# Where the layer-0 output projection of the first token tile is computed, and where its weight loads are awaited

A Trainium2 kernel in raw Bass, reviewed for correctness before it was run.

## The reference

~~~python
import math
import jax, jax.numpy as jnp
from jax import lax
import numpy as np
D_MODEL = 1024
BATCH = 1
SEQ = 512
DEPTH = 2
DEC_BATCH = 8
DEC_SEQ = 1
PAST_LEN = 2048
PAGE_SIZE = 128
N_A = DEPTH // 2
N_B = DEPTH - N_A
MIX_W = D_MODEL
MEM_W = D_MODEL // 4
TOK_W = MIX_W - MEM_W
H_A = 6
DH_A = TOK_W // H_A
H_B = 6
DV_B = TOK_W // H_B
DQK_B = DV_B // 2
H_M = 4
DH_M = MEM_W // H_M
N_MEM = 256
CHUNK = 128
Q_BLOCK = 128
N_GROUPS = 4
EXP_PER_GROUP = 4
N_EXPERTS = N_GROUPS * EXP_PER_GROUP
TOP_K_IN_GROUP = 2
D_EXPERT = D_MODEL // 4
ALPHA = (2.0 * DEPTH) ** 0.25
BETA = (8.0 * DEPTH) ** -0.25
LN_EPS = 1e-5
F32 = jnp.float32
A_SPLITS = (TOK_W, TOK_W, TOK_W, TOK_W, H_A, H_A, MEM_W)
B_SPLITS = (2 * H_B * DQK_B, MEM_W)
KV_SPLITS = (2 * H_B * DQK_B, H_B * DV_B)
A_IN = sum(A_SPLITS)
B_IN = sum(B_SPLITS)
KV_W = sum(KV_SPLITS)
kernel_name = 'yoco_mlstm_diffattn_hmoe_step'
def split_cols(a, sizes):
    return jnp.split(a, np.cumsum(sizes)[:-1].tolist(), axis=-1)
def layer_norm(x, g, b):
    xf = x.astype(F32)
    mu = jnp.mean(xf, axis=-1, keepdims=True)
    var = jnp.mean(jnp.square(xf - mu), axis=-1, keepdims=True)
    return ((xf - mu) * lax.rsqrt(var + LN_EPS)).astype(x.dtype) * g + b
def mlstm_chunk(state, inp):
    C, n, m = state
    q, k, v, ig, lf = inp
    L = q.shape[1]
    F = jnp.cumsum(lf, axis=1)
    src = ig - F
    logD = F[:, :, None, :] + src[:, None, :, :]
    causal = jnp.tril(jnp.ones((L, L), bool))
    logD = jnp.where(causal[None, :, :, None], logD, -jnp.inf)
    log_prev = F + m[:, None, :]
    m_t = jnp.maximum(log_prev, jnp.max(logD, axis=2))
    Dm = jnp.exp(logD - m_t[:, :, None, :])
    prev_scale = jnp.exp(log_prev - m_t)
    qk = jnp.einsum('bthd,bshd->btsh', q, k) * Dm
    num = jnp.einsum('btsh,bshd->bthd', qk, v) + prev_scale[..., None] * jnp.einsum('bthk,bhkv->bthv', q, C)
    den = jnp.sum(qk, axis=2) + prev_scale * jnp.einsum('bthk,bhk->bth', q, n)
    h = num / jnp.maximum(jnp.abs(den), jnp.exp(-m_t))[..., None]
    m_L = m_t[:, -1]
    w_src = jnp.exp(F[:, -1:, :] + src - m_L[:, None, :])
    c_scale = jnp.exp(F[:, -1] + m - m_L)
    C_new = c_scale[..., None, None] * C + jnp.einsum('bsh,bshk,bshv->bhkv', w_src, k, v)
    n_new = c_scale[..., None] * n + jnp.einsum('bsh,bshk->bhk', w_src, k)
    return (C_new, n_new, m_L), h
def mixer_a(x, w_in, b_i, b_f, state):
    B, T, _ = x.shape
    q, k, v, o, ig, fg, mq = split_cols(x @ w_in, A_SPLITS)
    q = q.reshape(B, T, H_A, DH_A).astype(F32)
    k = k.reshape(B, T, H_A, DH_A).astype(F32) * DH_A ** -0.5
    v = v.reshape(B, T, H_A, DH_A).astype(F32)
    ig = (ig + b_i).astype(F32)
    lf = jax.nn.log_sigmoid((fg + b_f).astype(F32))
    L = CHUNK if T % CHUNK == 0 else T
    nc = T // L
    def to_chunks(a):
        return jnp.moveaxis(a.reshape((B, nc, L) + a.shape[2:]), 1, 0)
    init = tuple(s.astype(F32) for s in state)
    final, h = lax.scan(mlstm_chunk, init, (to_chunks(q), to_chunks(k), to_chunks(v), to_chunks(ig), to_chunks(lf)))
    h = jnp.moveaxis(h, 0, 1).reshape(B, T, TOK_W)
    tok = (jax.nn.sigmoid(o.astype(F32)) * h).astype(x.dtype)
    return tok, mq, final
def memory_kv(mem, w_mem_kv):
    kv = jnp.einsum('bnd,ldc->lbnc', mem, w_mem_kv)
    k, v = jnp.split(kv, 2, axis=-1)
    shp = kv.shape[:3] + (H_M, DH_M)
    return k.reshape(shp), v.reshape(shp)
def mem_attention(mq, mem_k, mem_v):
    B, T, _ = mq.shape
    q = mq.reshape(B, T, H_M, DH_M)
    s = jnp.einsum('bthd,bmhd->bhtm', q, mem_k).astype(F32) * DH_M ** -0.5
    p = jax.nn.softmax(s, axis=-1).astype(mem_v.dtype)
    return jnp.einsum('bhtm,bmhd->bthd', p, mem_v).reshape(B, T, MEM_W)
def shared_kv(x, w_kv):
    B, T, _ = x.shape
    k, v = split_cols(x @ w_kv, KV_SPLITS)
    return k.reshape(B, T, 2, H_B, DQK_B), v.reshape(B, T, H_B, DV_B)
def diff_attn_prompt(q12, k12, v, lam):
    B, T = q12.shape[:2]
    nb = T // Q_BLOCK
    kpos = jnp.arange(T)
    def block(i):
        start = i * Q_BLOCK
        qb = lax.dynamic_slice_in_dim(q12, start, Q_BLOCK, axis=1)
        s = jnp.einsum('bqmhd,bkmhd->bmhqk', qb, k12).astype(F32) * DQK_B ** -0.5
        qpos = start + jnp.arange(Q_BLOCK)
        s = jnp.where(kpos[None, :] <= qpos[:, None], s, -jnp.inf)
        p = jax.nn.softmax(s, axis=-1)
        w = (p[:, 0] - lam * p[:, 1]).astype(v.dtype)
        return jnp.einsum('bhqk,bkhd->bqhd', w, v)
    o = lax.map(block, jnp.arange(nb))
    return jnp.moveaxis(o, 0, 1).reshape(B, T, H_B, DV_B)
def diff_attn_sample(q12, k12_new, v_new, k12_past, v_past, lam):
    T = q12.shape[1]
    P = k12_past.shape[1]
    sc = DQK_B ** -0.5
    s_past = jnp.einsum('bqmhd,bkmhd->bmhqk', q12, k12_past).astype(F32) * sc
    s_new = jnp.einsum('bqmhd,bkmhd->bmhqk', q12, k12_new).astype(F32) * sc
    s_new = jnp.where(jnp.tril(jnp.ones((T, T), bool)), s_new, -jnp.inf)
    p = jax.nn.softmax(jnp.concatenate([s_past, s_new], axis=-1), axis=-1)
    w = (p[:, 0] - lam * p[:, 1]).astype(v_new.dtype)
    return (jnp.einsum('bhqk,bkhd->bqhd', w[..., :P], v_past)
            + jnp.einsum('bhqk,bkhd->bqhd', w[..., P:], v_new))
def diff_lambda_init(li):
    return 0.8 - 0.6 * math.exp(-0.3 * li)
def mixer_b(x, w_in, lam_qk, g_sub, lam_init, attend):
    B, T, _ = x.shape
    q12, mq = split_cols(x @ w_in, B_SPLITS)
    q12 = q12.reshape(B, T, 2, H_B, DQK_B)
    lp = lam_qk.astype(F32)
    lam = jnp.exp(jnp.sum(lp[0] * lp[1])) - jnp.exp(jnp.sum(lp[2] * lp[3])) + lam_init
    o = attend(q12, lam).astype(F32)
    o = o * lax.rsqrt(jnp.mean(jnp.square(o), axis=-1, keepdims=True) + LN_EPS) * g_sub.astype(F32)
    o = (o * (1.0 - lam_init)).astype(x.dtype).reshape(B, T, TOK_W)
    return o, mq
def hier_moe(x, w_group, b_group, w_router, b_router, w1, w3, w2):
    shp = x.shape
    xt = x.reshape(-1, shp[-1])
    lg = (xt @ w_group + b_group).astype(F32)
    g = jnp.argmax(lg, axis=-1)
    p_g = jnp.take_along_axis(jax.nn.softmax(lg, axis=-1), g[:, None], axis=1)
    le = (xt @ w_router + b_router).astype(F32).reshape(-1, N_GROUPS, EXP_PER_GROUP)
    le_g = jnp.take_along_axis(le, g[:, None, None], axis=1)[:, 0]
    vals, idx = lax.top_k(le_g, TOP_K_IN_GROUP)
    wk = jax.nn.softmax(vals, axis=-1) * p_g
    eid = g[:, None] * EXP_PER_GROUP + idx
    combine = jnp.sum(jax.nn.one_hot(eid, N_EXPERTS, dtype=F32) * wk[..., None], axis=1)
    h = jax.nn.silu(jnp.einsum('nd,edf->nef', xt, w1)) * jnp.einsum('nd,edf->nef', xt, w3)
    y = jnp.einsum('nef,efd->nd', h * combine[..., None].astype(h.dtype), w2)
    return y.reshape(shp)
def layer_tail(x, tok, mq, mem_k, mem_v, li, P):
    m = mem_attention(mq, mem_k, mem_v).astype(tok.dtype)
    mix = jnp.concatenate([tok, m], axis=-1) @ P['w_out'][li]
    x = layer_norm(ALPHA * x + mix, P['ln_mix_g'][li], P['ln_mix_b'][li])
    ffn = hier_moe(x, P['w_group'][li], P['b_group'][li], P['w_router'][li], P['b_router'][li],
                   P['w_e1'][li], P['w_e3'][li], P['w_e2'][li])
    return layer_norm(ALPHA * x + ffn, P['ln_ffn_g'][li], P['ln_ffn_b'][li])
def trunk(x, mem_k, mem_v, a_state, make_attend, P):
    C_all, n_all, m_all = a_state
    new_C, new_n, new_m = [], [], []
    k_sh, v_sh, attend = None, None, None
    for li in range(DEPTH):
        if li < N_A:
            tok, mq, (C, n, m) = mixer_a(x, P['w_in_a'][li], P['b_igate'][li], P['b_fgate'][li],
                                         (C_all[li], n_all[li], m_all[li]))
            new_C.append(C)
            new_n.append(n)
            new_m.append(m)
        else:
            if li == N_A:
                k_sh, v_sh = shared_kv(x, P['w_kv_shared'])
                attend = make_attend(k_sh, v_sh)
            j = li - N_A
            tok, mq = mixer_b(x, P['w_in_b'][j], P['lambda_qk'][j], P['subln_g'][j], diff_lambda_init(li), attend)
        x = layer_tail(x, tok, mq, mem_k[li], mem_v[li], li, P)
    return x, jnp.stack(new_C), jnp.stack(new_n), jnp.stack(new_m), k_sh, v_sh
def setup_inputs(seed: int = 0) -> dict:
    key = jax.random.key(seed)
    ks = jax.random.split(key, 32)
    def nrm(i, shape, scale=1.0):
        return jax.random.normal(ks[i], shape, F32) * scale
    n_pages = PAST_LEN // PAGE_SIZE
    n_used = DEC_BATCH * n_pages
    n_phys = n_used + (n_used + 3) // 4
    page_table = jax.random.permutation(ks[0], n_phys)[:n_used].reshape(DEC_BATCH, n_pages).astype(jnp.int32)
    ds = D_MODEL ** -0.5
    w_in_a = nrm(11, (N_A, D_MODEL, A_IN), ds).at[:, :, 2 * TOK_W:3 * TOK_W].multiply(BETA)
    w_kv = nrm(17, (D_MODEL, KV_W), ds).at[:, 2 * H_B * DQK_B:].multiply(BETA)
    w_mem_kv = nrm(18, (DEPTH, D_MODEL, 2 * MEM_W), ds).at[:, :, MEM_W:].multiply(BETA)
    return {
        'x_prompt': nrm(1, (BATCH, SEQ, D_MODEL)),
        'x_sample': nrm(2, (DEC_BATCH, DEC_SEQ, D_MODEL)),
        'mem_prompt': nrm(3, (BATCH, N_MEM, D_MODEL)),
        'cache_mem_k': nrm(4, (DEPTH, DEC_BATCH, N_MEM, H_M, DH_M)),
        'cache_mem_v': nrm(5, (DEPTH, DEC_BATCH, N_MEM, H_M, DH_M), BETA),
        'state_mlstm_C': nrm(6, (N_A, DEC_BATCH, H_A, DH_A, DH_A), 0.2),
        'state_mlstm_n': nrm(7, (N_A, DEC_BATCH, H_A, DH_A), 0.2),
        'state_mlstm_m': nrm(8, (N_A, DEC_BATCH, H_A)),
        'cache_k': nrm(9, (n_phys, PAGE_SIZE, 2, H_B, DQK_B)),
        'cache_v': nrm(10, (n_phys, PAGE_SIZE, H_B, DV_B), BETA),
        'page_table': page_table,
        'w_in_a': w_in_a,
        'b_igate': nrm(12, (N_A, H_A), 0.1),
        'b_fgate': 3.0 + nrm(13, (N_A, H_A), 0.5),
        'w_in_b': nrm(14, (N_B, D_MODEL, B_IN), ds),
        'lambda_qk': nrm(15, (N_B, 4, DQK_B), 0.1),
        'subln_g': 1.0 + nrm(16, (N_B, DV_B), 0.02),
        'w_kv_shared': w_kv,
        'w_mem_kv': w_mem_kv,
        'w_out': nrm(19, (DEPTH, MIX_W, D_MODEL), MIX_W ** -0.5 * BETA),
        'ln_mix_g': 1.0 + nrm(20, (DEPTH, D_MODEL), 0.02),
        'ln_mix_b': nrm(21, (DEPTH, D_MODEL), 0.02),
        'ln_ffn_g': 1.0 + nrm(22, (DEPTH, D_MODEL), 0.02),
        'ln_ffn_b': nrm(23, (DEPTH, D_MODEL), 0.02),
        'w_group': nrm(24, (DEPTH, D_MODEL, N_GROUPS), ds),
        'b_group': nrm(25, (DEPTH, N_GROUPS), 0.01),
        'w_router': nrm(26, (DEPTH, D_MODEL, N_EXPERTS), ds),
        'b_router': nrm(27, (DEPTH, N_EXPERTS), 0.01),
        'w_e1': nrm(28, (DEPTH, N_EXPERTS, D_MODEL, D_EXPERT), ds),
        'w_e3': nrm(29, (DEPTH, N_EXPERTS, D_MODEL, D_EXPERT), ds),
        'w_e2': nrm(30, (DEPTH, N_EXPERTS, D_EXPERT, D_MODEL), D_EXPERT ** -0.5 * BETA),
    }
def reference(x_prompt, x_sample, mem_prompt, cache_mem_k, cache_mem_v, state_mlstm_C, state_mlstm_n,
              state_mlstm_m, cache_k, cache_v, page_table, w_in_a, b_igate, b_fgate, w_in_b, lambda_qk,
              subln_g, w_kv_shared, w_mem_kv, w_out, ln_mix_g, ln_mix_b, ln_ffn_g, ln_ffn_b, w_group,
              b_group, w_router, b_router, w_e1, w_e3, w_e2):
    P = {'w_in_a': w_in_a, 'b_igate': b_igate, 'b_fgate': b_fgate, 'w_in_b': w_in_b,
         'lambda_qk': lambda_qk, 'subln_g': subln_g, 'w_kv_shared': w_kv_shared, 'w_out': w_out,
         'ln_mix_g': ln_mix_g, 'ln_mix_b': ln_mix_b, 'ln_ffn_g': ln_ffn_g, 'ln_ffn_b': ln_ffn_b,
         'w_group': w_group, 'b_group': b_group, 'w_router': w_router, 'b_router': b_router,
         'w_e1': w_e1, 'w_e3': w_e3, 'w_e2': w_e2}
    Bp = x_prompt.shape[0]
    mem_k_p, mem_v_p = memory_kv(mem_prompt, w_mem_kv)
    zero_state = (jnp.zeros((N_A, Bp, H_A, DH_A, DH_A), F32), jnp.zeros((N_A, Bp, H_A, DH_A), F32),
                  jnp.zeros((N_A, Bp, H_A), F32))
    y_prompt, C_p, n_p, m_p, k_p, v_p = trunk(
        x_prompt, mem_k_p, mem_v_p, zero_state,
        lambda k, v: (lambda q, lam: diff_attn_prompt(q, k, v, lam)), P)
    Bs = x_sample.shape[0]
    n_pages = page_table.shape[1]
    k_past = cache_k[page_table].reshape((Bs, n_pages * PAGE_SIZE) + cache_k.shape[2:])
    v_past = cache_v[page_table].reshape((Bs, n_pages * PAGE_SIZE) + cache_v.shape[2:])
    y_sample, C_s, n_s, m_s, k_s, v_s = trunk(
        x_sample, cache_mem_k, cache_mem_v, (state_mlstm_C, state_mlstm_n, state_mlstm_m),
        lambda k, v: (lambda q, lam: diff_attn_sample(q, k, v, k_past, v_past, lam)), P)
    return (y_prompt, y_sample, mem_k_p, mem_v_p, C_p, n_p, m_p, k_p, v_p, C_s, n_s, m_s, k_s, v_s)
_drawn_inputs = setup_inputs
def setup_inputs(seed=0):
    import zlib
    import numpy as np
    out = dict(_drawn_inputs(seed))
    spreads = {}
    factors = {'cache_mem_k': 4.123,
     'cache_mem_v': 3.645,
     'subln_g': 17.895,
     'b_group': 5.728,
     'b_router': 18.917}
    for name, (base, spread) in spreads.items():
        noise = np.random.default_rng([zlib.crc32(name.encode()), seed]).standard_normal(out[name].shape)
        drawn = base * np.exp(spread * noise) if base else spread * noise
        out[name] = __import__('jax').numpy.asarray(drawn.astype(out[name].dtype))
    for name, factor in factors.items():
        out[name] = (out[name] * factor).astype(out[name].dtype)
    return out
~~~

## The kernel before

This version passed the check below.

Parts that the change does not touch are left out, as marked.

~~~python
from contextlib import ExitStack
import numpy as np
import concourse.bass as bass
import concourse.mybir as mybir
F32 = mybir.dt.float32
I32 = mybir.dt.int32
U32 = mybir.dt.uint32
ALU = mybir.AluOpType
ACT = mybir.ActivationFunctionType
AX = mybir.AxisListType
P = 128
D = 1024
KC = D // P
SEQ = 512
NB = 8
TOK = SEQ + NB
HALF = TOK // 2
PT = SEQ // P
NT = PT + 1
H = 6
HM = 4
DM = 64
NMEM = 256
MT = NMEM // P
TOKW = 768
QSCALE = float(P) ** -0.5
SSCALE = 64.0 ** -0.5
ALPHA = 4.0 ** 0.25
EPS = 1e-5
LAM_INIT = 0.8 - 0.6 * float(np.exp(-0.3))
NE = 16
NG = 4
FE = 256
CAP, OVR = 96, 64
OVER = 16
ZEROED = 8
CH = 32
FIXED = 4
NR = NE - FIXED
RANKS = ([(r, 4 if r == 0 else 3 if r < 7 else 2) for r in range(NR)],
         [(0, 5), (8, 1), (1, 5), (9, 1), (2, 4), (10, 1), (3, 4), (11, 1), (4, 3), (6, 2), (5, 3), (7, 2)])
CHUNKS = [[CAP // CH] * FIXED + [c for r, c in RANKS[l]] for l in range(2)]
NG = sum(CHUNKS[0]) * CH // P
assert all(sum(c) * CH == NG * P for c in CHUNKS)
ROWS0 = NG * P
ROWS = ROWS0 + OVER * OVR
WRING = 5
PAST = 2048
PAGES = PAST // P
N_PHYS = 160
RING = 4
SLAB = KC * 512
def rows(t):
    return P if t < PT else NB
ORDER = [PT] + list(range(PT))
CONSTS = {}
def _constants():
# ... lines 58 to 73 left out
    add("iota4", np.tile(np.arange(4)[None, :], (P, 5 * NT)))
    add("past", np.tile(OVR * np.arange(7)[None, :], (P, 1)))
# ... lines 76 to 81 left out
    add("places", np.tile(places.reshape(1, -1), (P, 1)))
    add("iotaov", np.tile(np.arange(OVER)[None, :], (P, 1)))
# ... lines 84 to 88 left out
    add("rank", np.tile(np.arange(CAP)[None, :] - 1000.0, (P, 1)))
    add("ids", np.stack([np.tile(np.arange(P)[:, None], (1, NT)), np.tile(P * np.arange(NT)[None, :], (P, 1))], -1).reshape(P, -1))
    return np.concatenate(parts, 1)
CONST_ARRAY = _constants()
LATER = CAP + 2 * NT
# ... lines 94 to 100 left out
def build(nc, I, O, stop=None):
    ctx = ExitStack()
    with ctx:
        def sb(name, shape, dt=F32, c=ctx):
            return c.enter_context(nc.sbuf_tensor(name, shape, dt))
        def sem(name):
            return ctx.enter_context(nc.semaphore(name))
        C = sb("C", [P, CONST_ARRAY.shape[1] - LATER])
# ... lines 109 to 112 left out
        X = sb("X", [P, NT, D])
        XT_AT = nc.sbuf_base
        XT = sb("XT", [P, KC, TOK])
        CAT_AT = nc.sbuf_base
        CAT = sb("CAT", [P, KC, TOK])
        MEMKT = sb("MEMKT", [P, 2, MT, NMEM])
        MEMV = sb("MEMV", [P, 2, MT, NMEM])
        MQ = sb("MQ", [P, MT, TOK])
        WR = sb("WR", [P, 2, KC, 20])
        NOV = sb("NOV", [P, 2], I32)
        SMALL = sb("SMALL", [P, 64])
        PG = sb("PG", [1, 4 * PAGES * 4], I32)
# ... lines 125 to 128 left out
        RANK = at("RANK", 135776, [P, LATER])
        IDS = at("IDS", 136224, [P, NT, 2], mybir.dt.bfloat16)
        W2 = at("W2", 49152, [P, 4, KC, 256])
        WOUT0 = at("WOUT0", 16384, [P, 2, KC, 512])
        PB = [ctx.enter_context(nc.psum_tensor(f"bank{i}", [P, 512], F32)) for i in range(8)]
        proj_done = sem("proj_done")
# ... lines 135 to 163 left out
        YS = nc.dram_tensor("YS", (ROWS, D), F32, kind="Internal").ap()
        lent = []
        def sem_a(name):
            lent.append(nc.alloc_semaphore(name))
            return lent[-1]
        WHR = 6
# ... lines 170 to 177 left out
        qrow_ready, qrow_out = sem_a("qrow_ready"), sem_a("qrow_out")
        wo_in = [sem_a("wo_in0"), sem_a("wo_in1")]
        cmk_in, cmv_in = sem_a("cmk_in"), sem_a("cmv_in")
        mt_act, mt_dve = sem_a("mt_act"), sem_a("mt_dve")
        xres_in, xs_in = sem("xres_in"), sem("xs_in")
        ms_ready, ms_max, ms_exp, ms_norm = sem("ms_ready"), sem("ms_max"), sem("ms_exp"), sem("ms_norm")
# ... lines 184 to 196 left out
        WH = at("WH", 0, [P, WHR, KC, 256])
        QK = at("QK", 49152, [P, 2 * H, TOK])
        V1 = at("V1", 74112, [P, NT, H, P + 1])
        SO = at("SO", 89600, [P, NT, TOKW])
        MEMT = at("MEMT", 104960, [P, KC, NMEM])
        DEC = at("DEC", 113152, [P, 1280])
        IG = at("IG", 118272, [H, TOK])
        FG = at("FG", 120352, [H, TOK])
        GC = at("GC", 122432, [H, SEQ])
        ROWM = at("ROWM", 124480, [H, SEQ])
        SRC = at("SRC", 126528, [H, SEQ])
        ROWA = at("ROWA", 128576, [H, TOK])
        DG = at("DG", 89600, [H, 3 * H * NB + PT * H])
        RC = at("RC", 130656, [P, PT, H])
        DC = at("DC", 130752, [P, PT - 1, H])
        COLS = at("COLS", 131264, [P, 2, PT, H])
        WS = at("WS", 131456, [P, PT, H])
        SBC = at("SBC", 131552, [P, 3, H, NB])
        SR = at("SR", 132128, [H, 3, NB])
        SLM = at("SLM", 132224, [H, 2, NB])
        DEN = at("DEN", 132288, [P, 2, PT])
        PR = at("PR", 132320, [P, 2, NB])
        WG = at("WG", 132384, [P, KC, 2 * H])
        SMP = at("SMP", 132768, [P, H, 5, NB])
        MB = at("MB", 133728, [P, SEQ])
        cat_all = CAT[:, :, :].rearrange("p k n -> p (k n)")
        ZERO = cat_all[:, 4 * TOK:4 * TOK + D]
        MKN = cat_all[:, H * TOK:H * TOK + 4 * NMEM].rearrange("p (l t n) -> p l t n", l=2, t=MT)[:, 0]
        CS = cat_all[:, H * TOK + 2 * NMEM:H * TOK + 2 * NMEM + (PT - 1) * (P + 1)].rearrange("p (c d) -> p c d", c=PT - 1)
        own_rows = ident.rearrange("p (j r) -> p r j", j=4)[:, 0:2, :]
        xspare = X[:, :, :].rearrange("p t d -> p (t d)")
        KW = xspare[:, 0:PT * P].rearrange("p (j d) -> p j d", j=PT)
        CN = xspare[:, 512:512 + H * (P + 1)].rearrange("p (h d) -> p h d", h=H)
        CB = xspare[:, 1536:3584].rearrange("p (s b d) -> p s b d", s=2, b=NB)
        VB = xspare[:, 3584:4608].rearrange("p (b d) -> p b d", b=NB)
        SW = xspare[:, 4608:4608 + 8 * H * NB].rearrange("p (s h b) -> p s h b", s=8, h=H)
        MROWS = nc.dram_tensor("MROWS", (H, SEQ), F32, kind="Internal").ap()
        VROWS = nc.dram_tensor("VROWS", (H, NB * P), F32, kind="Internal").ap()
        QIN = DEC[:, SEQ:2 * SEQ - P]
        QZ = DEC[:, 2 * SEQ - P:2 * SEQ - P + NB * 32].rearrange("p (b c) -> p b c", b=NB)
        QCR = DEC[:, 2 * SEQ - P + NB * 32:2 * SEQ + NB * 32]
        MX = at("MX0", 130848, [P, HM, 3, PT])
        SX = at("SX0", 131040, [P, 2, 4])
        CMV_LATE = at("CMV0", 118272, [P, NB - 2, MT, NMEM])
        qk_flat = QK[:, :, :].rearrange("p h n -> p (h n)")
        CMK_FIRST = qk_flat[:, 0:5 * MT * NMEM].rearrange("p (b m n) -> p b m n", b=5, m=MT)
        CM_KEYS = qk_flat[:, H * TOK:H * TOK + 5 * MT * NMEM].rearrange("p (b m n) -> p b m n", b=5, m=MT)
# ... lines 244 to 246 left out
        QM = x_flat[:, 2048:2560].rearrange("p (m b j) -> p m b j", m=MT, b=NB)
        PSM = x_flat[:, 2560:3072].rearrange("p (g n) -> p g n", g=2)
        PST = x_flat[:, 3072:3584]
        OM = x_flat[:, 3584:4096].rearrange("p (g n) -> p g n", g=2)
        HEAD_BANKS = [(0, 1), (3, 7), (2, 4), (5, 6)]
# ... lines 252 to 263 left out
        W_V, W_QK, W_SO = [0, 4, 8], [1, 3, 5, 7, 9, 11], [2, 6, 10]
        W_MQ, W_MEM = 12, [13, 14]
        WCOL = {}
# ... lines 267 to 274 left out
        NWH = len(WCOL)
# ... lines 276 to 339 left out
        SMALLS = PB[5][:, 256:256 + 5 * NB]
        with nc.Block() as block:
            @block.sync
            def _(sp):
# ... lines 344 to 391 left out
                for h in range(H):
# ... lines 393 to 398 left out
                    if h == H - 1:
# ... lines 400 to 405 left out
                        sp.wait_ge(proj_done, last_of[W_QK[H - 1]])
                        sp.dma_start(WOUT0[:, 1, :, :], I["w_out"][0][:, :, 512:1024]).then_inc(wo_in[1], 16)
                        sp.dma_start(WOUT0[:, 0, 4:KC, :], I["w_out"][0][:, 4:KC, 0:512]).then_inc(wo_in[0], 16)
                    state_back(h)
                    if h + 2 < H:
# ... lines 411 to 418 left out
                for u in before_num[H - 1][2:]:
                    sp.wait_ge(*emptied(u))
                sp.dma_start(O["mem_k"][0].rearrange("(t p) d -> p t d", p=P), MKN).then_inc(keys_kept, 16)
                sp.dma_start(CM_KEYS[:, 3:5], I["cmV"][0][:, 0:2]).then_inc(cmv_in, 16)
                sp.dma_start(CMV_LATE[:, :, :, :], I["cmV"][0][:, 2:NB]).then_inc(cmv_in, 16)
                sp.wait_ge(state_out[0], 48)
                sp.wait_ge(state_out[1], 48)
                sp.wait_ge(out_done, 16 * stores[0])
                sp.dma_start(X[:, 0:PT, :], I["x"].rearrange("(t p) d -> p t d", p=P)).then_inc(xres_in, 16)
                sp.wait_ge(proj_done, last_of[W_MEM[1]])
                sp.dma_start(WOUT0[:, 0, 0:4, :], I["w_out"][0][:, 0:4, 0:512]).then_inc(wo_in[0], 16)
                for u in after_num[H - 1][2:]:
                    sp.wait_ge(*emptied(u))
                store(sp, O["mem_v"][0].rearrange("(t p) d -> p t d", p=P), MEMV[:, 0, :, :])
                sp.wait_ge(rest_in, 48)
                sp.wait_ge(smp_done, 1)
                sp.dma_start(X[0:NB, PT, :], I["xs"]).then_inc(xs_in, 16)
            @block.tensor
            def _(pe):
                def project(units):
                    for u in units:
                        if u["prev"] is not None:
                            pe.wait_ge(*emptied(u["prev"]))
                        if u.get("gates"):
                            pe.wait_ge(wg_in, 16)
                            for k in range(KC):
                                if k % 4 == 0:
                                    pe.wait_ge(x_in[k // 4], 16)
                                for j in range(4):
                                    last = nc.tensor.matmul(PB[u["bank"]][32 * j:32 * j + H, 0:HALF], WG[:, k, H * (j // 2):H * (j // 2) + H],
                                                            XT[:, k, (j % 2) * HALF:(j % 2 + 1) * HALF], start=(k == 0), stop=(k == KC - 1))
                            last.then_inc(proj_done, 1)
                            continue
                        n = u["slab"]
                        pe.wait_ge(wh_in[n % WHR], 16 * (n // WHR + 1))
# ... lines 454 to 484 left out
                def pair_outputs(pair, bank):
                    pe.wait_ge(mt_act, 2 * pair + 2)
                    pe.wait_ge(mt_dve, 2 * pair + 2)
                    for m in range(MT):
# ... lines 489 to 510 left out
                def sample_outputs():
                    pe.wait_ge(cmv_in, 32)
                    pe.wait_ge(st2_out, 2)
                    pe.wait_ge(mt_act, HM)
                    pe.wait_ge(mt_dve, HM)
                    for g in range(2):
                        for m in range(MT):
                            for j in range(4):
                                last = nc.tensor.matmul(PB[5 + g][32 * j:32 * j + 32, 0:NMEM],
                                                        PST[:, (g * MT + m) * P + 32 * j:(g * MT + m) * P + 32 * j + 32],
                                                        cached_value(4 * g + j)[:, m, :], start=(m == 0), stop=(m == MT - 1))
                        last.then_inc(so_ready, 1)
                def sample_features():
                    pe.wait_ge(so_diag, 2)
                    for g in range(2):
                        for a in range(MT):
                            last = nc.tensor.matmul(PB[3][:, a * NB + 4 * g:a * NB + 4 * g + 4], OM[:, g, a * P:(a + 1) * P],
                                                    const("group_of"), start=True, stop=True)
                    last.then_inc(sf_ready, 2)
                def first_outputs(c):
                    pe.wait_ge(wo_in[c], 32 - 16 * c)
                    for k in range(H):
                        nc.tensor.matmul(PB[c][:, :], CAT[:, k, 0:P], WOUT0[:, c, k, :], start=(k == 0), stop=False)
                project(gate_unit)
                project(first_v)
                project(first_vs)
                project(first_qk)
                pe.wait_ge(consts_in, 16)
                pe.wait_ge(gates_d, 1)
                for q, row in ((0, SRC), (1, GC)):
                    for j in range(PT):
                        nc.tensor.transpose(PB[7][:, (q * PT + j) * H:(q * PT + j + 1) * H],
                                            row[:, P * j:P * (j + 1)], const("ident", 0, H, 0, H))
                pe.wait_ge(gates_b, 1)
                nc.tensor.matmul(PB[7][:, 64:64 + 3 * H * NB + PT * H], const("ones", 0, H), DG[:, :],
                                 start=True, stop=True).then_inc(cols_ready, 1)
                for h in range(H):
                    if h == 0:
                        for u in first_v[2:3] + first_qk:
                            pe.wait_ge(*emptied(u))
# ... lines 551 to 586 left out
                    for i in range(PT):
                        last = nc.tensor.matmul(num_of(i), decay(i), V1[:, i, h, :], start=True, stop=(i == 0))
                        if i > 0:
                            last = nc.tensor.matmul(num_of(i), QIN[:, P * (i - 1):P * i], CS[:, i - 1, :], start=False, stop=True)
                    last.then_inc(num_ready, 1)
                    pe.wait_ge(cn_out, h + 1)
# ... lines 593 to 604 left out
                    tokt = PB[6 if h + 1 < H else 4]
                    for i in range(PT):
                        last = nc.tensor.transpose(tokt[:, i * P:(i + 1) * P], SO[:, i, h * P:(h + 1) * P], ident)
                    last.then_inc(tokt_ready, 1)
                    nc.tensor.matmul(SMALLS[:, 0:2 * NB], const("ones"), PR[:, :, :].rearrange("p a b -> p (a b)"), start=True, stop=True)
                    pe.wait_ge(*emptied((first_vs + after_num[1] + after_num[3])[(0, 1, 6)[h // 2]]))
                    nc.tensor.transpose(SMALLS[:, 2 * NB:3 * NB], V1[0:NB, PT, h, 0:P], const("ident", 0, NB, 0, NB))
                    pe.wait_ge(*emptied(after_num[2 * (h // 2)][0]))
                    nc.tensor.transpose(SMALLS[:, 3 * NB:4 * NB], SO[0:NB, PT, h * P:(h + 1) * P], const("ident", 0, NB, 0, NB))
                    nc.tensor.matmul(SMALLS[:, 4 * NB:5 * NB], QCR, own_rows, start=True, stop=True).then_inc(qc_ready, 1)
                for u in after_num[H - 1]:
                    pe.wait_ge(*emptied(u))
                pe.wait_ge(tokt_out, H)
                pe.wait_ge(sm_out, H)
                pair_scores(1)
                turned_weights(0)
                turned_weights(1)
                pe.wait_ge(mt_act, 1)
                first_outputs(1)
                sample_scores()
                pair_outputs(0, 7)
                turned_weights(2)
                turned_weights(3)
                sample_weights()
                first_outputs(0)
                sample_outputs()
                pair_outputs(1, 2)
                sample_features()
            @block.scalar
            def _(act):
                link = act_chain.link
                def empty(units):
                    for u in units:
                        if u["by"] == "act":
                            act.wait_ge(proj_done, u["n"] + 1)
                            for cut, dst, func in u["outs"]:
                                last = nc.scalar.activation(dst, cut(PB[u["bank"]]), func)
                            last.then_inc(proj_act, 1)
                def exponentials(h):
                    act.wait_ge(e_ready, h + 1)
                    nc.scalar.activation(DEC[:, 0:SEQ], DEC[:, 0:SEQ], ACT.Exp, scale=-1.0)
                    for c in range(PT - 1):
# ... lines 647 to 673 left out
                for h in range(H):
# ... lines 675 to 696 left out
                    act.wait_ge(tokt_ready, h + 1)
                    nc.scalar.activation(CAT[:, h, 0:SEQ], PB[6 if h + 1 < H else 4][:, :], ACT.Copy).then_inc(tokt_out, 1)
                def turned_out(hh):
                    act.wait_ge(mt_ready, hh + 1)
                    nc.scalar.activation(turned_of(hh, 1), PB[HEAD_BANKS[hh][1]][:, :], ACT.Copy).then_inc(mt_act, 1)
                def pair_out(pair, bank):
                    act.wait_ge(mo_ready, 2 * pair + 2)
                    nc.scalar.activation(CAT[:, H + pair, 0:SEQ], PB[bank][:, :], ACT.Copy).then_inc(mo_out, 2)
                turned_out(0)
                turned_out(1)
# ... lines 707 to 718 left out
            def _(dve):
# ... lines 720 to 800 left out
                def sample_heads():
# ... lines 802 to 810 left out
                    link(ttt(acc, acc, qk, ALU.add))
                    ttt(CAT[:, 0:H, SEQ:TOK], acc, rden, ALU.mult).then_inc(smp_done, 1)
                def sample_queries():
                    link(nc.vector.memset(QM[:, :, :, :], 0.0))
# ... lines 815 to 898 left out
                dve.wait_ge(sf_ready, 2)
                nc.vector.tensor_copy(CAT[:, H:H + MT, SEQ:TOK], PB[3][:, 0:MT * NB].rearrange("p (a b) -> p a b", a=MT))
            @block.gpsimd
            def _(pool):
# ... lines 903 to 958 left out
        GT = at("GT", WRING * 24576, [P, 2, 2, P])
        cat_flat = CAT[:, :, :].rearrange("p k n -> p (k n)")
        xt_flat = XT[:, :, :].rearrange("p k n -> p (k n)")
        XG = cat_flat[:, 0:3 * D].rearrange("p (u d) -> p u d", u=3)
        YB = [cat_flat[:, 3 * D:4 * D], xt_flat[:, 3 * D:4 * D]]
        XGT = xt_flat[:, 0:2 * D].rearrange("p (u k n) -> p u k n", u=2, k=KC)
        SIL = xt_flat[:, 2 * D:2 * D + 512].rearrange("p (u n) -> p u n", u=2)
        GA = xt_flat[:, 2 * D + 512:3 * D].rearrange("p (u n) -> p u n", u=2)
        LANES, LAST = [], []
# ... lines 968 to 983 left out
        def output_and_norm(l):
            with ExitStack() as st:
                GB = at(f"GBM{l}", 122880, [P, 2, D])
                LNS = at(f"LNSM{l}", 131072, [P, 2, 20])
                LT = at(f"LT{l}", 131232, [20, TOK])
# ... lines 989 to 993 left out
                def w_out(c):
                    return WOUT0[:, c, :, :]
                with nc.Block() as block:
                    @block.sync
# ... lines 998 to 1004 left out
                            for c in range(2):
                                sp.dma_start(WM1[:, c, :, :], I["w_mem_kv"][1][:, :, 256 * c:256 * c + 256]).then_inc(mem1_w, 16)
                        for e in range(FIXED):
                            load_w2(sp, l, e, e)
                        sp.wait_ge(mm_ready, m0 + NT)
                        for e in (1, 2):
                            load_w13(sp, l, e, e)
                    @block.tensor
                    def _(pe):
                        if l == 1:
                            pe.wait_ge(wout_in, 32)
                        for i in range(NT + 1):
                            if i < NT:
                                t = order[i]
                                if i >= 2:
                                    pe.wait_ge(mm_used, m0 + i - 1)
                                for c in range(2):
                                    for k in range(H if l == 0 and i == 0 else 0, KC):
                                        if t < PT:
                                            last = nc.tensor.matmul(PB[2 * (i % 2) + c][:, :], CAT[:, k, t * P:(t + 1) * P],
                                                                    w_out(c)[:, k, :], start=(k == 0), stop=(k == KC - 1))
                                            continue
                                        for j in range(4):
                                            last = nc.tensor.matmul(PB[2 * (i % 2) + c][32 * j:32 * j + NB, 0:P], CAT[:, k, SEQ:TOK],
                                                                    w_out(c)[:, k, j * P:(j + 1) * P], start=(k == 0), stop=(k == KC - 1))
                                last.then_inc(mm_ready, 1)
                            if lag <= i < NT - 1 + lag:
                                transpose_tile(nc, pe, order[i - lag], n0 + i - lag)
                        def logits(t):
                            out, at = (PB[2], t * P if t < PT else 3 * P) if t != PT - 1 else (PB[3], 0)
                            for k in range(KC):
                                last = nc.tensor.matmul(out[0:20, at:at + rows(t)], WR[:, l, k, :], XT[:, k, t * P:t * P + rows(t)],
                                                        start=(k == 0), stop=(k == KC - 1))
                            return last
                        def turned_logits(t):
# ... lines 1040 to 1067 left out
                    def _(dve):
# ... lines 1069 to 1072 left out
                        for i, t in enumerate(order):
                            dve.wait_ge(mm_ready, m0 + i + 1)
                            if l == 0 and t == PT:
                                dve.wait_ge(xs_in, 16)
                            r = rows(t)
# ... lines 1078 to 1092 left out
        PICKED = FIXED * CAP // P
        XN = nc.dram_tensor("XN", (TOK, D), F32, kind="Internal").ap()
        HOT = nc.alloc_sbuf_tensor_at("HOT", [P, NT, FIXED, CAP], mybir.dt.bfloat16, offset=XT_AT)
        LATE = NG - PICKED
        PLACE = nc.alloc_sbuf_tensor_at("PLACE", [P, 2, NT, P], mybir.dt.bfloat16, offset=CAT_AT + 3 * D * 4)
        OWNER = nc.alloc_sbuf_tensor_at("OWNER", [P, 2, NT, 2, LATE], mybir.dt.bfloat16, offset=CAT_AT + 3 * D * 4 + 2 * NT * P * 2)
        def route(l, R):
# ... lines 1100 to 1110 left out
            def on_pe(pe):
# ... lines 1112 to 1131 left out
                nc.tensor.matmul(PB[3][:, 0:NT * NE], const("before"), MS[:, 2, :, :].rearrange("p t e -> p (t e)"),
                                 start=True, stop=False)
                pe.wait_ge(rk_in, 2 * l + 2)
                nc.tensor.matmul(PB[3][:, 0:NT * NE], const("ones"), OTH[:, 0:NT, :].rearrange("p t e -> p (t e)"),
                                 start=False, stop=True).then_inc(rk_ready, 1)
                if l == 0:
                    memory(1)
# ... lines 1139 to 1166 left out
            def on_pool(pool):
# ... lines 1168 to 1173 left out
                for g in range(PICKED, NG):
                    pool.wait_ge(xgt_ready, l * NG + g - 2)
                    nc.gpsimd.indirect_dma_start(XG[:, g % 3, :], None, XN, bass.IndirectOffsetOnAxis(ap=IDX[:, g:g + 1], axis=0)
                                                 ).then_inc(xg_first[g % 3], 16)
            def on_dve(dve, rest=False):
                def link(ins):
                    dve_chain.link(dve, ins)
# ... lines 1181 to 1321 left out
        def experts(l, R):
            BG = l * NG
# ... lines 1324 to 1344 left out
            def on_pe(pe):
                def turn(g):
                    pe.wait_ge(*rows_landed(g))
                    if l == 0 and g == 0:
                        pe.wait_ge(mem1_out, 5)
                    if g + BG > 0:
# ... lines 1351 to 1368 left out
                def late_ids():
                    pe.wait_ge(hot_ready, 3 * l + 3)
                    for t in range(NT):
                        for q in range(2):
                            last = nc.tensor.matmul(PB[7][:, 0:2 * LATE], PLACE[0:rows(t), q, t, :],
                                                    OWNER[0:rows(t), q, t, :, :].rearrange("p c g -> p (c g)"),
                                                    start=(t == q == 0), stop=(t == NT - 1 and q == 1))
                    last.then_inc(ids_ready, 1)
                def product(g):
# ... lines 1378 to 1407 left out
            def on_act(act, between):
# ... lines 1409 to 1413 left out
                def down(g):
                    act.wait_ge(y_done, g + BG + 1)
                    if l == 0 and g == 1:
                        act.wait_ge(mem1_kept, 32)
                    if g >= 2:
# ... lines 1419 to 1432 left out
            def on_dve(dve, between):
# ... lines 1434 to 1438 left out
                def down(g):
                    dve.wait_ge(y_done, g + BG + 1)
                    if l == 0 and g == 1:
                        dve.wait_ge(mem1_kept, 32)
                    if g >= 2:
# ... lines 1444 to 1462 left out
        def extra_tiles(l, R):
            EL = R["EL"]
            OVM = at(f"OVM{l}", 16384, [P, 2, NT, OVR])
            REL = R["KEY"][:, 1, 0:2 * NT].rearrange("p (q t) -> p q t", q=2)
            XOT, SO2, GO, GOT, YO = XGT[:, 0, :, 0:OVR], SIL[0:OVR, 0, :], GA[0:OVR, 0, :], GT[:, 0, :, 0:OVR], YB[0][0:OVR, :]
            BG = l * NG
# ... lines 1469 to 1554 left out
        def combination(l, R):
            YG = at(f"YG{l}", 0, [P, NT, 2, D])
            GB = at(f"GBF{l}", 40960, [P, 2, D])
            LNS = at(f"LNSF{l}", 134016, [P, 2, 20])
# ... lines 1559 to 1606 left out
            def on_dve(dve, first_tile=None):
# ... lines 1608 to 1632 left out
                for i in range(NT):
                    if i + 1 < NT:
                        residual(i + 1)
                    normed(i)
                    if first_tile and i == 3:
                        first_tile()
            return dict(sp=on_sp, pool=on_pool, act=on_act, dve=on_dve, first=n0)
        def feed_forward(l):
# ... lines 1641 to 1645 left out
            R = dict(LG=t("LG", [P, NT, 20]), GHV=t("GHV", [P, NT, 4]), T4=t("T4", [P, 2, NT, 4]), O5=t("O5", [P, 2, NT * 20]), M5=t("M5", [P, 2, NT * 5]),
                     O4=t("O4", [P, 3, NT * 16]), M4=t("M4", [P, 2, NT * 4]), MS=t("MS", [P, 3, NT, NE]), OTH=t("OTH", [P, NT + 1, NE]), RK=t("RK", [P, 2, NT, NE]),
                     SW2=t("SW2", [P, 6, NT]),
                     OV=t("OV", [P, 4, NE]), OVF=t("OVF", [P, NE * OVER]), ELF=t("ELF", [P, OVER + 1]), EL=t("EL", [P, OVER], I32),
                     SORT=t("SORT", [P, 2, NR, NR]), OH=t("OH", [P, NR, NR]), KEY=t("KEY", [P, 2, NR]), BC=t("BC", [P, 2, NE]), EXP=t("EXP", [P, NR], I32),
                     SLU=t("SLU", [P, 2, NT], U32), WT2=t("WT2", [P, 2, NT]), RKS=t("RKS", [P, NT, FIXED]), IDX=t("IDX", [P, NG], U32),
                     SLF=t("SLF", [P, 2, NT]))
# ... lines 1653 to 1685 left out
        WV = at("WV", 81920, [P, 3, KC, 256])
        Q12 = at("Q12", 81920, [P, H, TOK])
        K12 = at("K12", 94400, [P, H, TOK])
        VN = at("VN", 106880, [P, NT, TOKW])
        QD = at("QD", 122240, [P, H, NB, 32])
        KNEW = at("KNEW", 128384, [P, H, NB])
        VNEW = at("VNEW", 128576, [P, TOKW])
        LAM = at("LAM", 131648, [P, 8])
        PN = at("PN", 131680, [P, 2, NB])
        SD = at("SD", 131744, [P, 2, 16])
        SS = at("SS", 131872, [P, 3, H, PT])
        QM = at("QM", 132160, [P, MT, NB, 32])
        OS = at("OS", 134208, [P, 4, H, NB])
        MX = at("MX", 134976, [P, 2, 3, PT])
        SX = at("SX", 135072, [P, 2, 4])
        MD = at("MD", 135104, [P, 2, 3, 2])
        EPSC = at("EPSC", 135168, [P, 1])
        JUNK = at("JUNK", 135200, [P, P])
        PGS = at("PGS", 0, [P, 4, 4 * TOKW])
        PW = at("PW", 65536, [P, 2, 2, SEQ])
        PM = at("PM", 65536, [P, 2, PT, NMEM])
        WT = at("WT", 73728, [P, 2, PT, P])
        PMT = at("PMT", 73728, [P, MT, SEQ])
        OMD = at("OMD", 77824, [P, TOKW])
        PPO = at("PPO", 80896, [P, 2, P])
        PSM = at("PSM", 122240, [P, 2, NMEM])
        PST = at("PST", 124288, [P, 2, MT * P])
        OM = at("OM", 126336, [P, 2, NMEM])
        QSN = cat_flat[0:NB, 0:TOKW]
        def tokens_of(h):
            return Q12[:, h, 0:SEQ].rearrange("p (i d) -> p i d", i=PT)
        PP = CAT[:, :, :].rearrange("p k n -> p (k n)")[:, 0:2 * PAST].rearrange("p (g q n) -> p g q n", g=2, q=PAGES)
# ... lines 1718 to 1728 left out
        Q_AT = [(0, 1), (2, 1), (3, 1)]
# ... lines 1730 to 1734 left out
        TURNED = len(units)
# ... lines 1736 to 1741 left out
        K_ALL = len(units)
        units += feature_units(0, (0, 1), Q12)
        EARLY = len(units)
# ... lines 1745 to 1758 left out
        NLOAD = 2 * PAGES + 4 + 2 * PAGES
        POSTS = 4
# ... lines 1761 to 1798 left out
        for kind, n in items:
            mine = []
            while at_stream < len(stream):
                piece = softmax[at_softmax] if at_softmax < len(softmax) else None
                if piece and piece[0] == "own":
                    keys = stream.index(("k", piece[1], PAGES - 1, 1))
                    due = at_stream > keys and items.index(("unit", K_ALL - 1)) + 2 <= len(before)
                elif piece:
                    due = now >= own_at[piece[1] // 5] + 7.0 and sum(p[0] == "pt" for p in mine) < 1
                if piece and due:
                    own_at[piece[1]] = now
                    at_softmax += 1
                else:
                    piece = stream[at_stream]
                    if piece[0] == "v" and at_softmax < 6 * (piece[1] + 1) + (piece[1] == 0):
                        break
                    if piece[0] == "v" and spread(PAGES * piece[1] + piece[2]) > len(before):
                        break
                    if piece[0] == "cms" and items.index(("unit", nu - 1)) + 2 > len(before):
                        break
                    load = load_of(piece)
                    due = max(landing[load] if load is not None else 0.0, last_at + lags.get(piece[0], 0.0))
                    if due > now and (kind != "post" or n < POSTS or stream.index(("pf", 1)) <= at_stream):
                        break
                    at_stream += 1
                    last_at = now + takes[piece[0]]
                    if load is not None and piece[-1 if piece[0] == "k" else 0] in (1, "v"):
                        landing.append(max(landing[-1] + 4.4, now + 6.0))
                mine.append(piece)
# ... lines 1828 to 1836 left out
        for k, (kind, n) in enumerate(items):
            for piece in before[k]:
                if piece[0] in ("own", "pt"):
                    piece_after[piece] = on_bank.get(3)
                    on_bank[3] = piece
            if kind == "post" and n < POSTS:
                piece_after[kind, n] = on_bank.get(3)
                on_bank[3] = (kind, n)
# ... lines 1845 to 1848 left out
        for (kind, n), mine in zip(items + [("end", 0)], before):
            for piece in mine:
                load = load_of(piece)
                if load is not None and piece[-1 if piece[0] == "k" else 0] in (1, "v") and load + 4 < NLOAD:
                    plan.append(("page", load + 4))
            if kind == "unit":
# ... lines 1855 to 1884 left out
        with nc.Block() as block:
            @block.sync
            def _(sp):
# ... lines 1888 to 1920 left out
                for what, n in plan:
# ... lines 1922 to 1927 left out
                    else:
# ... lines 1929 to 1931 left out
                        for c in range(2):
                            sp.dma_start(WOUT0[:, c, :, :], I["w_out"][1][:, :, c * 512:(c + 1) * 512]).then_inc(wout_in, 16)
            @block.gpsimd
            def _(pool):
# ... lines 1936 to 1947 left out
            def _(pe):
                def page_ready(n):
                    pe.wait_ge(page_in[n % 4], page_count[n + 1][n % 4])
                def piece_k(g, p, half):
                    c, q = divmod(p, 4)
                    f, n = 4 * g + c, g * PAGES + p
                    bank = PB[6 + f % 2]
                    if q == 0 and half == 0:
                        if f == 0:
                            pe.wait_ge(proj_dve, units[TURNED]["emptied"])
# ... lines 1958 to 2143 left out
                for k in range(U0 - V0):
                    samples(k)
                    t, c = divmod(k, 3)
                    if c == 0:
                        pe.wait_ge(xt_out, n0 + t + 2)
                    if c == 2 and t + 2 < NT:
                        transpose_tile(nc, pe, ORDER[t + 2], n0 + t + 2, 1)
                    unit(V0 + k)
                pe.wait_ge(lam_in, 1)
                nc.tensor.matmul(PB[4][:, 0:2], const("ones", 0, DM), LAM[0:DM, 2:4], start=True, stop=True).then_inc(lam_sum, 1)
                for k, (kind, n) in enumerate(items):
# ... lines 2155 to 2166 left out
                    elif kind == "weights":
                        h, i = turns[n]
                        pe.wait_ge(dw_ready, n + 1)
                        if n % 2 == 1 and n + 2 < len(turns):
                            scores_free(n + 2)
                            map_scores(n + 2, 0).then_inc(odd_half, 1)
# ... lines 2173 to 2178 left out
                        last.then_inc(dt_ready, 1)
                        if n % 2 == 1 and n + 2 < len(turns):
                            pe.wait_ge(odd_half, n // 2 + 2)
                            map_scores(n + 2, 1).then_inc(ds_ready, 1)
# ... lines 2183 to 2205 left out
                    elif kind == "mem":
# ... lines 2207 to 2209 left out
                        else:
                            pe.wait_ge(mt_out, 2 * n)
                            if n + 1 < HM and n >= 1:
                                mem_scores(n + 1)
                        for m in range(MT):
# ... lines 2215 to 2225 left out
            def _(act):
# ... lines 2227 to 2241 left out
                def samples(k):
                    for kind, *a in before[k]:
                        if kind == "k" and a[1] % 4 == 3 and a[2] == 1:
                            fill(4 * a[0] + a[1] // 4)
                        elif kind == "own":
# ... lines 2247 to 2292 left out
                for k, (kind, n) in enumerate(items):
# ... lines 2294 to 2320 left out
                    elif kind == "post":
                        act.wait_ge(ot_ready, n + 1)
                        nc.scalar.activation(CAT[:, n, 0:SEQ], post_bank(n)[:, :], ACT.Copy, scale=SMALL[:, 10:11]).then_inc(ot_out, 1)
                    elif kind == "mem":
                        if 2 <= n + 1 < HM:
# ... lines 2326 to 2328 left out
                    elif kind == "memv":
                        act.wait_ge(mo_ready, HM + n + 1)
                        nc.scalar.activation(CAT[head_rows(n), H + n // 2, 0:SEQ], PB[2 * (n % 2)][head_rows(n), :], ACT.Copy).then_inc(mo_out, 1)
                samples(len(items))
            @block.vector
            def _(dve):
# ... lines 2335 to 2347 left out
                def samples(k):
                    for kind, *a in before[k]:
                        if kind == "k" and a[1] % 4 == 3 and a[2] == 1:
                            fill(4 * a[0] + a[1] // 4)
                        elif kind == "own":
# ... lines 2353 to 2378 left out
                        elif kind == "cmf":
                            g = a[0]
                            dve.wait_ge(sf_ready, 3 + g)
                            nc.vector.tensor_copy(CAT[:, H:H + MT, SEQ + 4 * g:SEQ + 4 * g + 4],
                                                  PB[6 + g][:, 0:8].rearrange("p (a b) -> p a b", a=MT)).then_inc(cf_done, 1)
                        elif kind == "vown":
# ... lines 2385 to 2401 left out
                        elif kind == "sq":
# ... lines 2403 to 2405 left out
                            link(nc.vector.tensor_tensor(OS[:, 0, :, :], OS[:, 0, :, :], OS[:, 3, :, :], ALU.mult))
                            link(nc.vector.tensor_scalar(CAT[:, 0:H, SEQ:TOK], OS[:, 0, :, :], SMALL[:, 10:11], 1.0 - LAM_INIT, ALU.mult, ALU.mult))
                def unit(i):
                    u = units[i]
# ... lines 2410 to 2549 left out
OUTS = {
# ... lines 2551 to 2558 left out
def lay_out(i):
    f = {k: np.asarray(v) for k, v in i.items()}
    x = np.concatenate([f["x_prompt"][0], f["x_sample"][:, 0]], 0)
    L = {
# ... lines 2563 to 2594 left out
def prepare(nc, inputs, stop=None):
    arrays, I, O = {}, {}, {}
    for name, a in lay_out(inputs).items():
        arrays["in_" + name] = a
        I[name] = nc.dram_tensor("in_" + name, a.shape, mybir.dt.from_np(a.dtype), kind="ExternalInput").ap()
    for name, shape in OUTS.items():
        O[name] = nc.dram_tensor("out_" + name, shape, F32, kind="ExternalOutput").ap()
    build(nc, I, O, stop)
    return arrays
def kernel(**inputs):
    import concourse.bacc as _bacc
    from concourse.bass_utils import run_bass_kernel_spmd as _run
    nc = _bacc.Bacc("TRN2", target_bir_lowering=False, num_devices=1)
    arrays = prepare(nc, inputs)
    r = _run(nc, [arrays], core_ids=[0]).results[0]
# ... lines 2610 to 2620 left out
~~~

## The change

The first block no longer starts the layer-0 output projection of token tile 0 ahead of time. `first_outputs` and its calls are gone, so banks 0 and 1 hold no open accumulation group across the block boundary. `output_and_norm` runs all eight contraction chunks for every tile of both layers. The sync engine now waits for the `w_out` loads at the end of the first block, so the weights have landed before the next block starts.

~~~diff
--- before.py
+++ after.py
@@ -432,8 +432,10 @@
                 store(sp, O["mem_v"][0].rearrange("(t p) d -> p t d", p=P), MEMV[:, 0, :, :])
                 sp.wait_ge(rest_in, 48)
                 sp.wait_ge(smp_done, 1)
                 sp.dma_start(X[0:NB, PT, :], I["xs"]).then_inc(xs_in, 16)
+                sp.wait_ge(wo_in[0], 32)
+                sp.wait_ge(wo_in[1], 16)
             @block.tensor
             def _(pe):
                 def project(units):
                     for u in units:
@@ -526,12 +528,8 @@
                         for a in range(MT):
                             last = nc.tensor.matmul(PB[3][:, a * NB + 4 * g:a * NB + 4 * g + 4], OM[:, g, a * P:(a + 1) * P],
                                                     const("group_of"), start=True, stop=True)
                     last.then_inc(sf_ready, 2)
-                def first_outputs(c):
-                    pe.wait_ge(wo_in[c], 32 - 16 * c)
-                    for k in range(H):
-                        nc.tensor.matmul(PB[c][:, :], CAT[:, k, 0:P], WOUT0[:, c, k, :], start=(k == 0), stop=False)
                 project(gate_unit)
                 project(first_v)
                 project(first_vs)
                 project(first_qk)
@@ -618,16 +616,13 @@
                 pe.wait_ge(sm_out, H)
                 pair_scores(1)
                 turned_weights(0)
                 turned_weights(1)
-                pe.wait_ge(mt_act, 1)
-                first_outputs(1)
                 sample_scores()
                 pair_outputs(0, 7)
                 turned_weights(2)
                 turned_weights(3)
                 sample_weights()
-                first_outputs(0)
                 sample_outputs()
                 pair_outputs(1, 2)
                 sample_features()
             @block.scalar
@@ -1018,9 +1013,9 @@
                                 t = order[i]
                                 if i >= 2:
                                     pe.wait_ge(mm_used, m0 + i - 1)
                                 for c in range(2):
-                                    for k in range(H if l == 0 and i == 0 else 0, KC):
+                                    for k in range(KC):
                                         if t < PT:
                                             last = nc.tensor.matmul(PB[2 * (i % 2) + c][:, :], CAT[:, k, t * P:(t + 1) * P],
                                                                     w_out(c)[:, k, :], start=(k == 0), stop=(k == KC - 1))
                                             continue
~~~

## The check

The check is the build for the chip, then a run in the instruction-level simulator with its race detector on. The run must end, and the outputs must be finite and agree with the reference within bounds. The ways it can end:

A. it passes
B. a data race: two accesses to the same memory (SBUF, PSUM or DRAM) that nothing orders, a PSUM bank conflict among them
C. a semaphore race: a wait that different increments can meet, or an increment or clear that is not ordered with a wait and can change what the wait sees
D. deadlock or hang: instructions wait on each other for ever, whether the build finds the cycle, the simulator stops, or the run times out
E. NaN or inf turns up in an output or on the way
F. wrong values: finite, but they differ from the reference by more than the check allows
G. a read of memory that was never written or still holds another tile's data, or an access out of bounds
H. the build refuses the kernel: no space, an operand or instruction that the hardware rules do not allow, or a check of the builder such as low-precision accumulation
I. the chip stops the program with an error

## The review, before the run

**WOUT0, load against use.** Three DMAs on sync fill it. `WOUT0[:, 1, :, :]` adds 16 to `wo_in[1]`. `WOUT0[:, 0, 4:KC, :]` and `WOUT0[:, 0, 0:4, :]` each add 16 to `wo_in[0]`. The new waits are `sp.wait_ge(wo_in[0], 32)` and `sp.wait_ge(wo_in[1], 16)`, exactly the full totals, so no partial count can satisfy them.

TensorE formerly waited itself. It now reads WOUT0 only in the next block, with no wait for `l == 0`, so the order rests on the join at the end of `nc.Block()`. The unchanged code already depends on that join. The last VectorE instruction of the first block, the `tensor_copy` into `CAT[:, H:H + MT, SEQ:TOK]`, carries no increment. TensorE reads those columns in the next block without a wait, and that version passed. Closed.

**Lent semaphores.** `wo_in` comes from `sem_a`, so it appears to be given back after the block. Some engine must therefore see all three DMAs finish inside the block, and the sync waits do that. `xres_in` and `xs_in` come from `sem` and are awaited later, as before.

**Deadlock.** Both sync waits follow the issue of all three DMAs in sync's own program. Nothing those DMAs need comes after the waits. TensorE only loses waits.

**Banks 0 and 1.** For `l == 0`, `i == 0`, the loop is now `for k in range(KC)` with `start=(k == 0)`, `stop=(k == KC - 1)`. The group opens by clearing the bank's `has_written` bits and closes after eight matmuls. Had the range stayed at `H`, `start` would never have been set; it did not stay. The order of accumulation over k is unchanged, so the sums match the old ones. In the first block, banks 0 and 1 are HEAD_BANKS[0], evacuated before the join. The second tile in `order` already wrote banks 2 and 3 straight after the join.

**Tile identity.** The old code computed `CAT[:, k, 0:P]`, so `order[0]` is tile 0 for layer 0. The new loop uses `t` throughout and would be right for any order. For `l == 1` the old range was already 0 to KC.

**Waits lost in the middle of TensorE's program.** This is the place that deserves the least trust, because `sample_scores` is not shown. The removed `pe.wait_ge(mt_act, 1)` and `wo_in` waits could have ordered something by accident.
- `sample_scores` cannot have used bank 1, since that bank held the open group from `first_outputs(1)`.
- Banks 2, 4, 5 and 6 belong to heads 2 and 3, still to be turned. Banks 0 and 3 are the likely targets. `turned_out` on ScalarE empties only `HEAD_BANKS[hh][1]`, so `mt_act` is not what frees either of them.
- `pair_outputs(0, 7)` waits for `mt_act` and `mt_dve` at 2.
- `sample_outputs` waits for `cmv_in` 32, `st2_out` 2, and both turned counts at HM. That covers banks 5 and 6.
- `pair_outputs(1, 2)` waits for 4, which covers bank 2.
- `sample_features` writes bank 3 after those waits and after `so_diag`.

VectorE also loses some indirect knowledge of ScalarE through `ss_ready`. Its likely next write is the maximum. If that goes to `SX0` at 131040..131072, it overlaps neither MX0 (ending at 131040) nor COLS (starting at 131264).

**Reuse of WOUT0 and CAT.** `load_w13` for slots 1 and 2 waits for `mm_ready` at `m0 + NT`, after all tiles. The added reads for tile 0 come before its own `mm_ready` increment. CAT heads 0 to 5 were already read in this block for the other tiles.

**Rest.** Shapes and dtypes are unchanged: 512 fp32 columns per bank, and no increment was removed. No visible call of `first_outputs` remains.

Chances: A 0.92, B 0.03, C 0.01, D 0.01, E 0.005, F 0.01, G 0.005, H 0.005, I 0.005.

Forecast: A

## The result

The version passed the check. It also gave the right result on a Trainium2 chip.

## An earlier try

An earlier version of this change failed with a semaphore race:

~~~text
SemaphoreRace: Pool (I-2305) clears semaphore 156:wo_in0 from 32 to 0 but is not ordered after these increments of it, which may then land after it:
  SP (I-198) (incremented it to 32)
~~~

From that version to this one:

~~~diff
--- before.py
+++ after.py
@@ -427,18 +427,20 @@
                 sp.dma_start(X[:, 0:PT, :], I["x"].rearrange("(t p) d -> p t d", p=P)).then_inc(xres_in, 16)
                 sp.wait_ge(proj_done, last_of[W_MEM[1]])
                 sp.dma_start(WOUT0[:, 0, 0:4, :], I["w_out"][0][:, 0:4, 0:512]).then_inc(wo_in[0], 16)
                 for u in after_num[H - 1][2:]:
                     sp.wait_ge(*emptied(u))
                 store(sp, O["mem_v"][0].rearrange("(t p) d -> p t d", p=P), MEMV[:, 0, :, :])
                 sp.wait_ge(rest_in, 48)
                 sp.wait_ge(smp_done, 1)
                 sp.dma_start(X[0:NB, PT, :], I["xs"]).then_inc(xs_in, 16)
+                sp.wait_ge(wo_in[0], 32)
+                sp.wait_ge(wo_in[1], 16)
             @block.tensor
             def _(pe):
                 def project(units):
                     for u in units:
                         if u["prev"] is not None:
                             pe.wait_ge(*emptied(u["prev"]))
                         if u.get("gates"):
                             pe.wait_ge(wg_in, 16)
                             for k in range(KC):
@@ -1000,21 +1002,18 @@
                         for e in range(FIXED):
                             load_w2(sp, l, e, e)
                         sp.wait_ge(mm_ready, m0 + NT)
                         for e in (1, 2):
                             load_w13(sp, l, e, e)
                     @block.tensor
                     def _(pe):
                         if l == 1:
                             pe.wait_ge(wout_in, 32)
-                        else:
-                            pe.wait_ge(wo_in[0], 32)
-                            pe.wait_ge(wo_in[1], 16)
                         for i in range(NT + 1):
                             if i < NT:
                                 t = order[i]
                                 if i >= 2:
                                     pe.wait_ge(mm_used, m0 + i - 1)
                                 for c in range(2):
                                     for k in range(KC):
                                         if t < PT:
                                             last = nc.tensor.matmul(PB[2 * (i % 2) + c][:, :], CAT[:, k, t * P:(t + 1) * P],
~~~

## Which parts matter

Each of these was run through the same check:

- the change without its part at lines 436 to 436 (from `@block.tensor`) of the kernel before: failed with a semaphore race ("SemaphoreRace: Pool (I-2305) clears semaphore 156:wo_in0 from 32 to 0 but is not ordered after these increments of it, which may then land after it: /   SP (I-198) (incremented it to 32)")
- the change without its part at lines 530 to 533 (from `def first_outputs(c):`) of the kernel before: passed the check

## Why

**The loads of WOUT0 and the semaphores that count them.** Sync issues three loads. `WOUT0[:, 1, :, :]` adds 16 to `wo_in[1]`. `WOUT0[:, 0, 4:KC, :]` and `WOUT0[:, 0, 0:4, :]` add 16 each to `wo_in[0]`.

The old `first_outputs` waited with `pe.wait_ge(wo_in[c], 32 - 16 * c)`, which is 32 for c = 0 and 16 for c = 1. Those two waits did two jobs. They ordered TensorE's reads of WOUT0 after the loads, and they made the loads finish inside the first block. The second job matters because `wo_in` comes from `sem_a`, which keeps its semaphores in the list `lent`, and Pool later clears `wo_in0`, as the tool message shows.

The runs decide where the replacement waits must stand. The earlier try kept the same two waits at the same numbers, but on TensorE at the head of the layer-0 program in `output_and_norm`. It failed because Pool's clear of `wo_in0` "from 32 to 0" was "not ordered after" SP's increment. The present change without its two sync waits failed with the same message.

With `sp.wait_ge(wo_in[0], 32)` and `sp.wait_ge(wo_in[1], 16)` at the end of sync's first-block program, the check passes. So a wait on the reader's side in the next block is too late for the clear. The wait on sync inside the first block was in time, which fits the reading that the end of that block orders sync's waits before Pool's clear.

**TensorE's reads in the next block.** For `l == 0` the printed code holds no wait on the weights; only `if l == 1: pe.wait_ge(wout_in, 32)` remains. With the race detector on, the passing run fits the reading that the same end of block orders those reads after sync's waits.

**The counts.** Both waits ask for the full total. A wait for 16 on `wo_in[0]` could be met while one of its two loads is still in flight. That slip was not run.

**No cycle.** All three loads stand before the waits in sync's own program, and nothing that sync issues later is needed to finish them.

**The accumulation group in banks 0 and 1.** Before, chunks 0 to 5 (`H` = 6) were added in the first block with `stop=False`, and chunks 6 and 7 in the next one. Now `for k in range(KC)` runs all eight in one place, with `start=(k == 0)` and `stop=(k == KC - 1)`. The order over k is the same. Leaving the range at `H` while removing `first_outputs` would have dropped six chunks and never set `start` for the first tile. That was not run.

**Waits that vanished from TensorE's first program.** `pe.wait_ge(mt_act, 1)` guarded bank 1 for `first_outputs(1)`. Later steps have their own waits: `pair_outputs(0, 7)` waits for 2 on `mt_act` and `mt_dve`, and `sample_outputs` waits for HM on both. The passing run shows that no remaining step needed the removed wait.

**The deleted definition.** The change that keeps the text of `first_outputs` but never calls it also passed, so that deletion is inert.

**Not settled.** The tool named only `wo_in0`, so no run shows what happens with the wait on `wo_in[1]` alone removed. The failing runs report a semaphore race and do not tell whether the version with no wait at all also has a data race on WOUT0. The lines of the clear are not printed; its engine and its order are known from the message alone.

## On a chip

This version also gave the right result on a Trainium2 chip, but that run shows only the timings it met. The Trainium skill, page "DMA: Bandwidth & Descriptors", says that only the full count on a DMA's semaphore means that all its data has landed, so the waits at 32 and 16 do not depend on how the transfers are spread over the engines. Whether the unordered clear of the earlier try would show on a chip rests on nothing shown.

## The review in hindsight

The forecast was right. The deciding step was "`wo_in` comes from `sem_a`, so it appears to be given back after the block. Some engine must therefore see all three DMAs finish inside the block, and the sync waits do that." The earlier try and the run without the sync waits confirm that for `wo_in[0]`: both fail at Pool's clear of `wo_in0`. For `wo_in[1]` no run shows it. The review also took the end of the block as what orders TensorE's reads. It supported this with unchanged code that already leaned on it, the last `tensor_copy` into CAT, which carries no increment.

The distrust went to the `mt_act` and `wo_in` waits removed from TensorE's program, and the passing run closes that worry. The waits with the live history were the sync ones: of the two parts tried out, they are the one whose absence fails the check. The review did state why they are needed, and with them in place its low chance for letter C fits the result.

## What to carry to other kernels

When a consumer moves to a later block, list every job that its old wait did. Besides guarding the data, it may have been the only thing that ordered a semaphore's last increments before that semaphore is cleared for reuse. Put a wait for the full count inside the block that borrows the semaphore, on an engine whose end the clear follows, and check that the moved reader is ordered after that wait too; the same wait in the next block failed here. When part of an accumulation is moved, check that its range, `start` and `stop` moved with it.
